# A change to a kernel

A Trainium2 kernel in Tile. Each change is traced through the code before it is run; then its result is given, and at the end why.

## The inputs

From the reference program:

~~~python
D_MODEL = 2048
BATCH = 1
SEQ = 256
DEPTH = 1
S5_WIDTH = D_MODEL // 2
S5_GROUP = 16
S5_GROUPS = S5_WIDTH // S5_GROUP
S5_STATE = 64
S5_DT_MIN = 0.001
S5_DT_MAX = 0.1
DN_HEADS = 8
DN_DK = 128
DN_DV = 128
DN_QK_WIDTH = DN_HEADS * DN_DK
DN_V_WIDTH = DN_HEADS * DN_DV
DN_CONV = 4
DN_CHUNK = 64
DN_DT_MIN = 0.001
DN_DT_MAX = 0.1
FFN_DIM = 5632
FFN_CONV = 3
NORM_EPS = 1e-6
OFF_U = S5_WIDTH
OFF_QKV = OFF_U + 2 * DN_QK_WIDTH + DN_V_WIDTH
OFF_Z = OFF_QKV + DN_V_WIDTH
OFF_BETA = OFF_Z + DN_HEADS
OFF_ALPHA = OFF_BETA + DN_HEADS
OFF_GS = OFF_ALPHA + D_MODEL
N_IN = OFF_GS + D_MODEL
SPLITS = [OFF_U, OFF_QKV, OFF_Z, OFF_BETA, OFF_ALPHA, OFF_GS]
kernel_name = "hybrid_s5_gdn_convffn"
~~~

The reference program's inputs, by name, type and shape:

~~~text
x: float32 [1, 256, 2048]
mix_norm_w: float32 [1, 2048]
w_in: float32 [1, 2048, 9232]
s5_log_dt: float32 [1, 64]
s5_a_re: float32 [1, 64, 64]
s5_a_im: float32 [1, 64, 64]
s5_b_re: float32 [1, 64, 64, 16]
s5_b_im: float32 [1, 64, 64, 16]
s5_c_re: float32 [1, 64, 16, 64]
s5_c_im: float32 [1, 64, 16, 64]
s5_d: float32 [1, 1024]
s5_glu_w: float32 [1, 1024, 4096]
dn_conv_w: float32 [1, 4, 3072]
dn_a_log: float32 [1, 8]
dn_dt_bias: float32 [1, 8]
dn_norm_w: float32 [1, 128]
dn_proj_w: float32 [1, 1024, 2048]
w_out: float32 [1, 2048, 2048]
ffn_norm_w: float32 [1, 2048]
ffn_up: float32 [1, 2048, 11264]
ffn_conv_w: float32 [1, 3, 11264]
ffn_down: float32 [1, 5632, 2048]
final_norm_w: float32 [2048]
~~~

## The kernel

This version passes the check below. Parts that the changes do not touch are left out, as marked.

~~~python
import math
from contextlib import ExitStack
import numpy as np
import concourse.bass as bass
import concourse.tile as tile
from concourse import mybir
from concourse._compat import with_exitstack
F32 = mybir.dt.float32
F32R = mybir.dt.float32r
AF = mybir.ActivationFunctionType
ALU = mybir.AluOpType
AX = mybir.AxisListType
PSUM = bass.MemoryType.PSUM
T = 256
D = 2048
KD = D // 128
S5W = 1024
NCT = S5W // 128
NQ = 32
M2 = T // 2
H = 8
DK = 128
FF = 5632
NFF = FF // 128
EPS = 1e-6
MAGIC = 1.5 * 2.0 ** 23
TWO_PI = 2.0 * math.pi
C1 = 6.28125
C2 = 1015.0 / 524288.0
C3 = float(np.float32(TWO_PI - C1 - C2))
PI_IN = 3.1415925
TURN = 6.2831850
RATES = (1.7, 0.8, 1.2, 2.0)
EVAC = 2500
WARM = 8
NORM = (2.3, 2.3)
STEPS = (2, 3, 4)
_C = {}
def _consts():
    cols = []
    off = 0
    def add(name, a):
        nonlocal off
        _C[name] = (off, off + a.shape[1])
        off += a.shape[1]
        cols.append(a.astype(np.float32))
    p = np.arange(128)
    r = p % 64
    par = p // 64
    c = np.arange(64)
    same = par[:, None] == par[None, :]
    add("ident", np.eye(128))
    add("e4", (p % 32 == 0)[:, None])
    add("sel", (p[:, None] % 16 == np.arange(16)[None, :]) & (p[:, None] < 32))
    first = off
    add("pw", np.stack([np.full(128, 0.5)] * 4 + [np.full(128, -0.5)] * 4, 1))
    add("i2", (r[:, None] == c[None, :]))
    add("neg", np.where(c[None, :] >= r[:, None], 0.0, -1e30))
    add("m1", ((r[:, None] % 2 == 0) & (c[None, :] == r[:, None] + 1)))
    for b in (2, 4, 8, 16, 32):
        rb, cb = r[:, None] // b, c[None, :] // b
        add(f"m{b}", (rb % 2 == 1) & (cb == rb - 1))
    second = off
    add("tri", (p[:, None] <= p[None, :]) & same)
    add("suf", (p[:, None] > p[None, :]) & same)
    add("par0", np.repeat((par == 0)[:, None], 128, 1))
    add("par1", np.repeat((par == 1)[:, None], 128, 1))
    add("same", same)
    return first, second, np.ascontiguousarray(np.concatenate(cols, 1))
NCONST_A, NCONST_B, _CONST = _consts()
_W = (128, 9, 264, 96)
COLS = [(sum(_W[:i]), sum(_W[:i + 1])) for i in range(4)]
NCOL_A, NCOL_B, NCOL = (COLS[i][1] for i in (1, 2, 3))
def f32(ap):
    return ap.bitcast(F32)
@with_exitstack
def hybrid_trunk(ctx: ExitStack, tc: tile.TileContext, x, x_t, cols, s5_bc, w_in, s5_glu_w, dn_a_log, dn_dt_bias,
                 dn_proj_w, w_out, ffn_up, ffn_down, final_norm_w, consts, out):
    nc = tc.nc
    V, A, G, PE, SP = nc.vector, nc.scalar, nc.gpsimd, nc.tensor, nc.sync
    x, out = x[0], out[0]
    w_in, glu_w, dn_proj_w, w_out = w_in[0], s5_glu_w[0], dn_proj_w[0], w_out[0]
    ffn_up, ffn_down = ffn_up[0], ffn_down[0]
    base = ctx.enter_context(tc.tile_pool(name="base", bufs=1))
    wp = ctx.enter_context(tc.tile_pool(name="wp", bufs=2))
    ev = ctx.enter_context(tc.tile_pool(name="ev", bufs=2))
    pmm = ctx.enter_context(tc.tile_pool(name="pmm", bufs=4, space=PSUM))
    paux = ctx.enter_context(tc.tile_pool(name="paux", bufs=4, space=PSUM))
    def aux():
        return paux.tile([128, 512], F32, tag="aux", name="aux")
# ... lines 91 to 94 left out
    def load(w, kc, kk, c0, ncol):
        wr = wp.tile([128, kk, ncol], F32, tag="wr", name="wr", bufs=3)
        with tc.high_priority(offset=3000):
            SP.dma_start(wr, w[kc * 128:(kc + kk) * 128, c0:c0 + ncol].rearrange("(k p) c -> p k c", p=128))
        return wr
    def load_split(w, kc, kk, c0, ncol):
        wr = ahead.pop(0) if ahead else load(w, kc, kk, c0, ncol)
        parts = []
        hk = kk // 2
        for i in range(2):
# ... lines 105 to 107 left out
            wh = pool.tile([128, hk, ncol], F32R, tag="wh", name="wh", bufs=nb)
            wl = pool.tile([128, hk, ncol], F32R, tag="wl", name="wl", bufs=nb)
# ... lines 110 to 114 left out
    def bank():
        return pmm.tile([128, 512], F32, tag="mm", name="mm")
    def stream(w, kt, c0, ncol, acts, on_tile, first_ct=None, halves=True, bank=bank):
        nt = ncol // 128
        ct0 = c0 // 128 if first_ct is None else first_ct
        kk = min(kt, 1024 // ncol)
        ps = [bank() for _ in range(nt)]
        for kc in range(0, kt, kk):
            for k, (wh, wl) in enumerate(load_split(w, kc, kk, c0, ncol)):
                kg = kc + k
                first, last = kg == 0, kg == kt - 1
                for j in range(nt):
                    cs = slice(j * 128, (j + 1) * 128)
                    if halves:
                        PE.matmul(ps[j], wh[:, cs], acts[:, kg, :], start=first, stop=False)
                    else:
                        PE.matmul(ps[j][:, :T], wh[:, cs], acts[:, kg, :T], start=first, stop=False)
                        PE.matmul(ps[j][:, :T], wh[:, cs], acts[:, kg, T:], start=False, stop=False)
                    PE.matmul(ps[j][:, :T], wl[:, cs], acts[:, kg, :T], start=False, stop=last)
            yield
        for j in range(nt):
            on_tile(ct0 + j, ps[j])
    def stream_tok(w, kt, c0, acts, on_block, col0=None, tail=0):
        ps = [bank() for _ in range(2)]
        def mms(kc, wt, h):
            for k, (wh, wl) in enumerate(wt):
                kg = kc + k
                hi = acts[:, kg, 128 * h:128 * (h + 1)]
                lo = acts[:, kg, T + 128 * h:T + 128 * (h + 1)]
                PE.matmul(ps[h], hi, wh, start=(kg == 0), stop=False)
                PE.matmul(ps[h], hi, wl, start=False, stop=False)
                PE.matmul(ps[h], lo, wh, start=False, stop=(kg == kt - 1))
# ... lines 147 to 160 left out
    def evac(ps, dst):
        tmp = ev.tile([128, T], F32, tag="evt", name="evt")
        A.copy(tmp, ps[:, T:])
        V.tensor_tensor(dst, ps[:, :T], tmp, op=ALU.add)
    def split(src, hi, lo):
        A.copy(hi, src)
        V.tensor_tensor(lo, src, f32(hi), op=ALU.subtract)
    def chain(*gens):
        for g in gens:
            yield from g
    def blocks(w, kt, c0, c1, acts, on_tile, first_ct=None, halves=True):
        for c in range(c0, c1, 256):
            yield from stream(w, kt, c, 256, acts, on_tile,
                              None if first_ct is None else first_ct + (c - c0) // 128, halves)
    def blocks_tok(w, kt, c0, c1, acts, on_block):
        for c in range(c0, c1, 512):
            yield from stream_tok(w, kt, c, acts, on_block, c - c0)
    later = []
    def defer(steps, f):
        later.append([steps, f])
    def drive(main, aux_gen=None, rate=1.0):
        acc = 0.0
        for _ in main:
            due = [e for e in later if e[0] <= 1]
            later[:] = [[n - 1, f] for n, f in later if n > 1]
            for _, f in due:
                f()
            if aux_gen is not None:
                acc += rate
                while acc >= 1.0:
                    acc -= 1.0
                    next(aux_gen, None)
    def drain(gen):
        for _ in gen:
            pass
    pcol = base.tile([128, NCOL_B], F32, name="pcol")
    cmix, cd, cff = (pcol[:, a:b] for a, b in COLS[:3])
    cff = cff.rearrange("p (k c) -> p k c", k=3)
    cst = base.tile([128, NCONST_A], F32, name="cst")
    half_pi = base.tile([128, 1], F32, name="half_pi")
    mh = base.tile([128, 2], F32, name="mh")
    rs = base.tile([128, 2], F32, name="rs")
    rb = base.tile([128, T], F32, name="rb")
    hbuf = base.tile([128, KD, 2 * T], F32R, tag="h", name="h1")
    p1stack = ExitStack()
    p1 = p1stack.enter_context(tc.tile_pool(name="p1", bufs=1))
    xt = p1.tile([128, KD, T], F32, tag="g16a", name="xt")
    xv = x_t.rearrange("(k p) t -> p k t", p=128)
    def C(name):
        a, b = _C[name]
        return cst[:, a:b]
    ident = C("ident")
    V.memset(half_pi, math.pi / 2)
    V.memset(mh, -0.5)
    p2stack = ExitStack()
    p2 = p2stack.enter_context(tc.tile_pool(name="p2", bufs=1))
    kq = p2.tile([128, 2, 4, 4, 2, 64], F32, name="kq")
    vv = p2.tile([128, 4, 4, 2, 64], F32, name="vv")
    zt = p2.tile([128, 4, 4, 2, 64], F32, name="zt")
    ustack = ExitStack()
    u = ustack.enter_context(tc.tile_pool(name="up", bufs=1)).tile([128, NCT, 2, M2], F32, name="u")
    s5stack = ExitStack()
    s5 = s5stack.enter_context(tc.tile_pool(name="s5", bufs=1))
    prm = s5.tile([128, NCOL - NCOL_B], F32, name="prm")
    lr, li, ldt = prm[:, :32], prm[:, 32:64], prm[:, 64:96]
    with tc.high_priority(offset=10000):
        last = None
        def then(dst, src):
            nonlocal last
            if last is None:
                last = SP.dma_start(dst, src)
            else:
                with tc.issue_after(last.ins):
                    last = SP.dma_start(dst, src)
        def then_w(k, n=2):
            nonlocal last
            if n == 2:
                ahead.append(wp.tile([128, 2, 512], F32, tag="wr", name="wr", bufs=3))
            then(ahead[-1][:, k % 2:k % 2 + n], w_in[k * 128:(k + n) * 128, :512].rearrange("(k p) c -> p k c", p=128))
        ahead.append(wp.tile([128, 2, 512], F32, tag="wr", name="wr", bufs=3))
        then_w(0, 1)
        then(xt[:, 0:2], xv[:, 0:2])
        then(pcol[:, :NCOL_A], cols[:, :NCOL_A])
        then_w(1, 1)
        then(prm, cols[:, NCOL_B:])
        then(xt[:, 2:4], xv[:, 2:4])
        then_w(2)
        then(xt[:, 4:6], xv[:, 4:6])
        then_w(4)
        then(xt[:, 6:8], xv[:, 6:8])
        then_w(6)
        then(xt[:, 8:12], xv[:, 8:12])
        then_w(8)
        then(cst, consts[:, :NCONST_A])
        then(xt[:, 12:16], xv[:, 12:16])
        then(pcol[:, NCOL_A:], cols[:, NCOL_A:NCOL_B])
    scr0 = s5.tile([128, 4096], F32, tag="scr", name="scr0")
    pos = [0]
    def sl(n, *dims):
        a = scr0[:, pos[0]:pos[0] + n]
        pos[0] += n
        return a
    eb, dt, lrdt, mag, th = (sl(32) for _ in range(5))
    ones = zt.rearrange("p n h g s -> p (n h g s)")[:, :128]
# ... lines 265 to 269 left out
    G.tensor_tensor(dt, eb, ldt, op=ALU.pow)
    def split_x(k):
        w = cmix[:, 96 + k:97 + k]
        A.activation(hbuf[:, k, :T], xt[:, k], AF.Copy, scale=w)
        V.scalar_tensor_tensor(hbuf[:, k, T:], xt[:, k], w, f32(hbuf[:, k, :T]), op0=ALU.mult, op1=ALU.subtract)
    def warm_up():
        ps = aux()
        for _ in range(WARM):
            PE.matmul(ps[:, :128], ones, ones, start=True, stop=True)
    warm_up()
    def norm_x():
        ps = aux()
        for k in range(KD):
            split_x(k)
            if k % 2:
                A.activation(sqx[:, T * (k - 1):T * (k + 1)], xt[:, k - 1:k + 1].rearrange("p k t -> p (k t)"), AF.Square)
            if k % 4 == 3:
                for j in range(4):
                    PE.matmul(ps[32 * j:32 * j + 32, :T], ones[:, :32], sqx[:, T * (k - 3 + j):T * (k - 2 + j)], start=(k == 3),
                              stop=(k == KD - 1), skip_group_check=True, tile_position=(0, 32 * j))
            if k == 5:
                V.tensor_tensor(lrdt, lr, dt, op=ALU.mult)
                V.tensor_tensor(th, li, dt, op=ALU.mult)
                recent["mag"] = G.tensor_tensor(mag, eb, lrdt, op=ALU.pow)
            yield
        with tc.high_priority(offset=1000):
            V.tensor_copy(tot, ps[:, :T])
        ps = aux()
        for h in range(2):
            PE.matmul(ps[:, h:h + 1], tot[:, 128 * h:128 * (h + 1)], C("e4"), start=True, stop=True)
        with tc.high_priority(offset=1000):
            V.tensor_scalar(rs, ps[:, :2], 1.0 / D, EPS, op0=ALU.mult, op1=ALU.add)
            recent["rs"] = G.tensor_tensor(rs, rs, mh, op=ALU.pow)
        yield
        with tc.high_priority(offset=1000):
            for h in range(2):
                A.activation(dg0[:, 128 * h:128 * (h + 1)], ident, AF.Copy, scale=rs[:, h:h + 1])
        ps = aux()
        PE.matmul(ps[:, :T], ones, dg0, start=True, stop=True)
        recent["rb"] = A.copy(rb, ps[:, :T])
        while not waiting:
            yield
        for ct, ps in waiting:
            on_u(ct, ps)
        yield
    bx = s5.tile([128, NCT, 2, 2, 128], F32, name="bx")
    ct_ = s5.tile([128, 4, NCT, 128], F32, name="ct")
    ht = s5.tile([128, NCT, 128], F32, name="ht")
    lo_t = s5.tile([128, NQ, 16], F32, name="lo_t")
    hi_t = s5.tile([128, NQ, 8], F32, name="hi_t")
    col = s5.tile([128, 5, NQ], F32, name="col")
    us = s5.tile([128, NCT, 2, M2], F32, name="us")
    def s5_prep():
        bn = s5.tile([128, 2, NQ, 16], F32, tag="X", name="bn")
        SP.dma_start(bn.rearrange("p i q h -> p i (q h)"), s5_bc[:, :2])
        n0, hl, ll = sl(32), sl(32), sl(32)
        V.tensor_scalar(n0, th, 1.0 / TWO_PI, MAGIC, op0=ALU.mult, op1=ALU.add)
        V.tensor_scalar(n0, n0, MAGIC, None, op0=ALU.subtract)
        V.scalar_tensor_tensor(hl, n0, -C1, th, op0=ALU.mult, op1=ALU.add)
        V.scalar_tensor_tensor(hl, n0, -C2, hl, op0=ALU.mult, op1=ALU.add)
# ... lines 330 to 337 left out
        V.tensor_scalar(nk, nk, MAGIC, None, op0=ALU.subtract)
# ... lines 339 to 342 left out
        V.tensor_tensor(ang, hk, lk, op=ALU.add)
# ... lines 344 to 349 left out
        A.activation(cs, ab, AF.Sin, bias=half_pi, scale=-1.0)
# ... lines 351 to 373 left out
        V.tensor_tensor(den, lr, lr, op=ALU.mult)
        V.tensor_tensor(t0, li, li, op=ALU.mult)
        V.tensor_tensor(den, den, t0, op=ALU.add)
        V.reciprocal(den, den)
        yield
        V.tensor_tensor(cr, nr, lr, op=ALU.mult)
        V.tensor_tensor(t0, ai, li, op=ALU.mult)
        V.tensor_tensor(cr, cr, t0, op=ALU.add)
        V.tensor_tensor(cr, cr, den, op=ALU.mult)
        V.tensor_tensor(ci, ai, lr, op=ALU.mult)
        V.tensor_tensor(t0, nr, li, op=ALU.mult)
        V.tensor_tensor(ci, ci, t0, op=ALU.subtract)
        V.tensor_tensor(ci, ci, den, op=ALU.mult)
        yield
        t1 = s5.tile([128, NQ, 16], F32, tag="tmp", name="t1", bufs=2)
        t2 = s5.tile([128, NQ, 16], F32, tag="tmp", name="t2", bufs=2)
        def cmul(o, i, f_re, f_im):
            fr = f_re[:, :, None].to_broadcast([128, NQ, 16])
            fi = f_im[:, :, None].to_broadcast([128, NQ, 16])
            V.tensor_tensor(t1, i[0], fr, op=ALU.mult)
            V.tensor_tensor(t2, i[1], fi, op=ALU.mult)
            V.tensor_tensor(o[0], t1, t2, op=ALU.subtract)
            yield
            V.tensor_tensor(t1, i[0], fi, op=ALU.mult)
            V.tensor_tensor(t2, i[1], fr, op=ALU.mult)
            V.tensor_tensor(o[1], t1, t2, op=ALU.add)
            yield
# ... lines 401 to 404 left out
        bm = p1.tile([128, 2, NQ, 2, 2, 16], F32, tag="g16a", name="bm")
# ... lines 406 to 411 left out
        for _ in range(STEPS[0]):
# ... lines 413 to 422 left out
        cn = s5.tile([128, 2, NQ, 16], F32, tag="tab", name="cn")
# ... lines 424 to 431 left out
        for q0 in range(0, NQ, 16):
            q = slice(q0, q0 + 16)
            t1 = s5.tile([128, 16, 32], F32, tag="tmp", name="t1", bufs=2)
            t2 = s5.tile([128, 16, 32], F32, tag="tmp", name="t2", bufs=2)
# ... lines 436 to 446 left out
        ps = aux()
# ... lines 448 to 458 left out
    def s5_tile(c):
        scr = s5.tile([128, 4, 1024], F32, tag="scr", name="scr")
        av, bv, zv, wv = (scr[:, i, :].rearrange("p (q i m) -> p q i m", q=4, i=2) for i in range(4))
        tab = s5.tile([128, 2, 4, M2], F32, tag="tab", name="tab")
        tn = s5.tile([128, 4, 8, 16], F32, tag="tmp", name="tn", bufs=2)
        rn = s5.tile([128, 4, 8, 16], F32, tag="tmp", name="rn", bufs=2)
# ... lines 465 to 467 left out
        V.tensor_scalar(rn, tn, MAGIC, None, op0=ALU.add)
        V.scalar_tensor_tensor(tn, rn, MAGIC, tn, op0=ALU.subtract, op1=ALU.subtract)
# ... lines 470 to 493 left out
        X = s5.tile([128, 2, 4, M2 + 1], F32, tag="X", name="X")
# ... lines 495 to 502 left out
        ps = aux()
# ... lines 504 to 515 left out
    def s5_all():
        yield from s5_prep()
        for c in range(NCT):
            yield from s5_tile(c)
    def on_u(ct, ps):
        with tc.high_priority(offset=EVAC):
            V.tensor_tensor(u[:, ct].rearrange("p e m -> p m e"), ps[:, :T].rearrange("p (m e) -> p m e", e=2),
                            rb.rearrange("p (m e) -> p m e", e=2), op=ALU.mult)
        if ct % 4 == 3:
            cs = slice(ct - 3, ct + 1)
            for s in range(2):
                for b in range(2):
                    for e in range(2):
                        pr = 2 * s + b
                        G.dma_start(us[64 * b + 32 * e:64 * b + 32 * e + 32, cs, s, :], u[32 * pr:32 * pr + 32, cs, e, :])
    waiting = []
    def on_u_late(ct, ps):
        waiting.append((ct, ps))
    def chunked(t, hd):
        return t[:, :, hd % 4, hd // 4, :]
    def by_chunk(ap):
        return ap.rearrange("p (n s) -> p n s", n=4)
    def on_qkv(ct, ps):
        c = ct - 8
        pad = ev.tile([128, 3 + T], F32, tag="pad", name="pad")
        G.memset(pad[:, :3], 0.0)
        with tc.high_priority(offset=EVAC):
            V.tensor_tensor(pad[:, 3:], ps[:, :T], rb, op=ALU.mult)
        acc = ev.tile([128, T], F32, tag="cacc", name="cacc")
        A.activation(acc, pad[:, 3:], AF.Copy, scale=cmix[:, 72 + c:73 + c])
        for k in (2, 1, 0):
            V.scalar_tensor_tensor(acc, pad[:, k:k + T], cmix[:, 24 * k + c:24 * k + c + 1], acc, op0=ALU.mult, op1=ALU.add)
        A.activation(chunked(kq[:, 1 - c // 8] if c < 16 else vv, c % 8), by_chunk(acc), AF.Silu)
    def on_z(ct, ps):
        tmp = ev.tile([128, T], F32, tag="evt", name="evt")
        with tc.high_priority(offset=EVAC):
            V.tensor_tensor(tmp, ps[:, :T], rb, op=ALU.mult)
        A.activation(chunked(zt, ct - 32), by_chunk(tmp), AF.Silu)
    nx = norm_x()
    for _ in range(4):
        next(nx)
    s5g = chain(nx, s5_all())
    drive(stream(w_in, KD, 0, 512, hbuf, on_u_late, halves=False), nx, NORM[0])
    drive(stream(w_in, KD, 512, 256, hbuf, on_u, halves=False, bank=aux), nx, NORM[1])
    drain(nx)
    drive(stream(w_in, KD, 768, 256, hbuf, on_u, halves=False), s5g, RATES[0])
    drive(blocks(w_in, KD, 1024, 4096, hbuf, on_qkv, halves=False), s5g, RATES[1])
    drive(blocks(w_in, KD, 4096, 5120, hbuf, on_z, halves=False), s5g, RATES[2])
    g1 = p1.tile([128, 2, D], F32, tag="g16a", name="g1")
    def gate(dst):
        def f(c0, h, ps):
            recent["sig"] = A.activation(dst[:, h, c0:c0 + 512], ps, AF.Sigmoid, scale=rs[:, h:h + 1])
        return f
    drive(blocks_tok(w_in, KD, 5136, 7184, hbuf, gate(g1)), s5g, RATES[2])
    drain(s5g)
    s5stack.close()
    rstack = ExitStack()
    rp_ = rstack.enter_context(tc.tile_pool(name="rp", bufs=1, side="right"))
    ys5 = rp_.tile([128, NCT, 2 * T], F32R, name="ys5")
    ydn = rp_.tile([128, H, 2 * T], F32R, name="ydn")
    g2 = rp_.tile([128, 2, D], F32, name="g2")
    with tc.issue_after(recent["sig"].ins):
        for c in range(NCT):
            y = ev.tile([128, T], F32, tag="cacc", name="yg")
# ... lines 580 to 582 left out
    dn = p2stack.enter_context(tc.tile_pool(name="dn", bufs=1))
    gt = dn.tile([128, 16], F32, name="gt")
    bt = dn.tile([128, 16], F32, name="bt")
    eg = dn.tile([128, 4, 16], F32, name="eg")
    neg_eg = dn.tile([128, 16], F32, name="neg_eg")
    dtab = dn.tile([128, 16, 64], F32, name="dtab")
    st = dn.tile([128, 2, 4, 128], F32, name="st")
    cst2 = dn.tile([128, NCONST_B - NCONST_A], F32, name="cst2")
    sums = dn.tile([128, 4, 128], F32, tag="vn", name="sums")
    same = dn.tile([128, 128], F32, tag="sq", name="same", bufs=2)
    vec = dn.tile([128, 2, H], F32, name="vec")
    SP.dma_start(cst2, consts[:, NCONST_A:NCONST_B])
    SP.dma_start(sums.rearrange("p i n -> p (i n)"), consts[:, NCONST_B:NCONST_B + 512])
    SP.dma_start(same, consts[:, NCONST_B + 512:])
    SP.dma_start(vec[:, 0], dn_a_log[0:1].to_broadcast([128, H]))
    SP.dma_start(vec[:, 1], dn_dt_bias[0:1].to_broadcast([128, H]))
    def K(name):
        a, b = _C[name]
        return cst2[:, a - NCONST_A:b - NCONST_A]
    def stream_ba():
        ps = bank()
        wr = wp.tile([128, KD, 16], F32, tag="wr", name="wr", bufs=3)
        SP.dma_start(wr, w_in[:, 5120:5136].rearrange("(k p) c -> p k c", p=128))
        for kc in range(0, KD, 4):
            wb = wp.tile([128, 4, 128], F32R, tag="wh", name="wb", bufs=4)
            G.memset(f32(wb[:, :, 32:]), 0.0)
            split(wr[:, kc:kc + 4], wb[:, :, :16], wb[:, :, 16:32])
            for k in range(4):
                PE.matmul(ps, wb[:, k, :], hbuf[:, kc + k, :], start=(kc + k == 0), stop=(kc + k == KD - 1))
            yield
        recent["ba"] = ps
    def decays(ps):
        bap = ev.tile([128, T], F32, tag="cacc", name="bap")
        A.copy(bap[:32], ps[:32, T:])
        V.tensor_tensor(bap[:32], ps[:32, :T], bap[:32], op=ALU.add)
        V.tensor_tensor(bap[:32], bap[:32], rb[:32], op=ALU.mult)
        for _ in range(STEPS[1]):
            yield
        na = dn.tile([128, 1, H], F32, name="na")
        A.activation(na[:, 0], vec[:, 0], AF.Exp)
        pt = aux()
        for n in range(4):
            for g in range(2):
                PE.matmul(pt[64 * g:64 * g + 64, 16 * n:16 * (n + 1)], bap[:32, 64 * n:64 * n + 64], C("sel")[:32], start=True, stop=True)
        pv = pt[:, :64].rearrange("p (n s e) -> p n s e", n=4, s=2)
        w = dn.tile([128, 16, 4, H], F32, tag="o", name="w", bufs=2)
        xa, m, ab, e, s, s2, p, t, b = (w[:, i] for i in range(9))
        A.activation(b, pv[:, :, 0, :], AF.Exp, scale=-1.0)
        V.tensor_scalar(b, b, 1.0, None, op0=ALU.add)
        V.tensor_tensor(xa, pv[:, :, 1, :], vec[:, 1:2].to_broadcast([128, 4, H]), op=ALU.add)
        V.tensor_scalar(m, xa, 0.0, None, op0=ALU.max)
        V.scalar_tensor_tensor(ab, xa, -1.0, xa, op0=ALU.mult, op1=ALU.max)
        A.activation(e, ab, AF.Exp, scale=-1.0)
        V.tensor_scalar(t, e, 2.0, None, op0=ALU.add)
        V.reciprocal(t, t)
        V.tensor_tensor(s, e, t, op=ALU.mult)
        V.tensor_tensor(s2, s, s, op=ALU.mult)
# ... lines 640 to 642 left out
        V.scalar_tensor_tensor(p, p, 1.0, s, op0=ALU.add, op1=ALU.mult)
        V.scalar_tensor_tensor(m, p, 2.0, m, op0=ALU.mult, op1=ALU.add)
        g4, b4 = (a.rearrange("p (n h) -> p n h", n=4) for a in (gt, bt))
        for g in range(2):
            r, hs = slice(64 * g, 64 * g + 64), slice(4 * g, 4 * g + 4)
            V.reciprocal(b4[r], b[r, :, hs])
            V.scalar_tensor_tensor(g4[r], m[r, :, hs], -1.0, na[r, :, hs].to_broadcast([64, 4, 4]), op0=ALU.mult, op1=ALU.mult)
        for _ in range(STEPS[2]):
            yield
        pc = aux()
        for i in range(4):
            PE.matmul(pc[:, 16 * i:16 * (i + 1)], sums[:, i, :], gt, start=True, stop=True)
        gc = dn.tile([128, 16], F32, name="gc")
        A.activation(eg.rearrange("p i n -> p (i n)"), pc[:, :64], AF.Exp)
        V.tensor_copy(gc, pc[:, :16])
        V.tensor_scalar(neg_eg, eg[:, 0], -1.0, None, op0=ALU.mult)
        for q in range(2):
            gb = gc[:, 8 * q:8 * q + 8, None].to_broadcast([128, 8, 64])
            dg = dn.tile([128, 8, 64], F32, tag="vs", name="dg", bufs=2)
            V.tensor_tensor(dg, K("i2")[:, None, :].to_broadcast([128, 8, 64]), gb, op=ALU.mult)
            yield
            pd = aux()
            PE.matmul(pd, same, dg.rearrange("p h c -> p (h c)"), start=True, stop=True)
            t = dn.tile([128, 8, 64], F32, tag="o", name="t", bufs=2)
            V.tensor_tensor(t, pd.rearrange("p (h c) -> p h c", h=8), gb, op=ALU.subtract)
            V.tensor_tensor(t, t, K("neg")[:, None, :].to_broadcast([128, 8, 64]), op=ALU.add)
            A.activation(dtab[:, 8 * q:8 * q + 8], t, AF.Exp)
    def h4(ap):
        return ap.rearrange("p (h c) -> p h c", h=4)
    def bc4(ap, n):
        return ap[:, :, None].to_broadcast([ap.shape[0], 4, n])
    def cat(ap):
        return ap.rearrange("p h c -> p (h c)")
    held = {}
    def dn_pre(n):
        i4 = slice(4 * n, 4 * n + 4)
        sm = dn.tile([128, 6, 8], F32, tag="sm", name="sm", bufs=4)
        ssq, rp, brk, f_ = (sm[:, i] for i in range(4))
        ke = dn.tile([128, 4, 128], F32, tag="ke", name="ke", bufs=3)
        for i in range(2):
            ps = aux()
            for h in range(4):
                PE.transpose(ps[:, 128 * h:128 * (h + 1)], kq[:, i, n, h].rearrange("p g s -> p (g s)"), ident)
            sq = dn.tile([128, 128], F32, tag="sq", name="sq", bufs=2)
            for h in range(4):
                A.activation(sq, ps[:, 128 * h:128 * (h + 1)], AF.Square, accum_out=ssq[:, 4 * i + h:4 * i + h + 1])
            if i == 0:
                V.tensor_tensor(ke, h4(ps), bc4(eg[:, 1, i4], 128), op=ALU.mult)
            yield
        V.tensor_scalar(ssq, ssq, EPS, None, op0=ALU.add)
# ... lines 693 to 695 left out
        yield
        ps = aux()
        for h in range(4):
            for g in range(2):
                PE.matmul(ps[64 * g:64 * g + 64, 128 * h:128 * (h + 1)], kq[:, 0, n, h, g], kq[:, :, n, h, g],
                          start=True, stop=True)
        par = n % 2
        tm = dn.tile([128, 4, 64], F32, tag=f"tm{par}", name="tm")
        at = dn.tile([128, 4, 64], F32, tag="at", name="at", bufs=3)
        xm = dn.tile([128, 4, 64], F32, tag="xm", name="xm", bufs=3)
        nm = dn.tile([128, 4, 64], F32, tag=f"nm{par}", name="nm")
        pm = dn.tile([128, 4, 64], F32, tag=f"pm{par}", name="pm")
        psv = ps.rearrange("p (h i s) -> p h i s", h=4, i=2)
        V.tensor_tensor(tm, dtab[:, i4], bc4(brk[:, :4], 64), op=ALU.mult)
        V.tensor_tensor(tm, psv[:, :, 0], tm, op=ALU.mult)
        V.tensor_tensor(at, psv[:, :, 1], dtab[:, i4], op=ALU.mult)
        yield
        def cb(name):
            return K(name)[:, None, :].to_broadcast([128, 4, 64])
        def mm(lhs, rhs):
            ps = aux()
            for h in range(4):
                for g in range(2):
                    r = slice(64 * g, 64 * g + 64)
                    PE.matmul(ps[r, 64 * h:64 * (h + 1)], lhs[r, h, :], rhs[r, h, :], start=True, stop=True)
            return h4(ps[:, :256])
        V.tensor_tensor(xm, tm, cb("m1"), op=ALU.mult)
        V.tensor_tensor(xm, cb("i2"), xm, op=ALU.subtract)
        V.transpose(cat(nm), cat(xm))
        yield
        for b in (2, 4, 8, 16, 32):
            V.tensor_tensor(pm, mm(tm, nm), cb(f"m{b}"), op=ALU.mult)
            yield
            if b < 32:
                V.tensor_tensor(nm, nm, mm(xm, pm), op=ALU.subtract)
                V.transpose(cat(xm), cat(nm))
            else:
                done = V.tensor_tensor(xm, xm, mm(pm, xm), op=ALU.subtract)
            yield
        with tc.issue_after(done.ins):
            V.tensor_scalar(f_[:, :4], rp[:, 4:], DK ** -0.5, None, op0=ALU.mult)
        vs = dn.tile([128, 4, 128], F32, tag="vs", name="vs", bufs=2)
        ps = aux()
        for h in range(4):
            PE.transpose(ps[:, 128 * h:128 * (h + 1)], vv[:, n, h].rearrange("p g s -> p (g s)"), ident)
        V.tensor_tensor(vs, h4(ps), bc4(rp[:, :4], 128), op=ALU.mult)
        held[n] = sm, ke, at, xm, vs
        yield
    rows = [slice(64 * g, 64 * g + 64) for g in range(2)]
    def dn_loop(n):
        sm, ke, at, xm, vs = held.pop(n)
        _, rp, brk, f_, so, tt = (sm[:, i] for i in range(6))
        o = dn.tile([128, 4, 128], F32, tag="o", name="o", bufs=2)
        vn = dn.tile([128, 4, 128], F32, tag="vn", name="vn")
        first = n == 0
        if not first:
            ps = aux()
            for h in range(4):
                for g in range(2):
                    PE.matmul(ps[rows[g], 128 * h:128 * (h + 1)], kq[:, 0, n, h, g], st[:, g, h], start=True, stop=True)
            for h in range(4):
                V.scalar_tensor_tensor(vs[:, h], ps[:, 128 * h:128 * (h + 1)], neg_eg[:, 4 * n + h:4 * n + h + 1],
                                       vs[:, h], op0=ALU.mult, op1=ALU.add)
            ps = aux()
            for h in range(4):
                for g in range(2):
                    PE.matmul(ps[rows[g], 128 * h:128 * (h + 1)], kq[:, 1, n, h, g], st[:, g, h], start=True, stop=True)
            for h in range(4):
                A.activation(o[:, h], ps[:, 128 * h:128 * (h + 1)], AF.Copy, scale=eg[:, 0, 4 * n + h:4 * n + h + 1])
            yield
        ps = aux()
        for h in range(4):
            for g in range(2):
                PE.matmul(ps[rows[g], 128 * h:128 * (h + 1)], xm[rows[g], h, :], vs[rows[g], h, :], start=True, stop=True)
        V.tensor_tensor(vn, h4(ps), bc4(brk[:, :4], 128), op=ALU.mult)
        yield
        if n < 3:
            pss = [aux() for _ in range(2)]
            for h in range(4):
                for g in range(2):
                    PE.matmul(pss[g][:, 128 * h:128 * (h + 1)], ke[rows[g], h, :], vn[rows[g], h, :], start=True, stop=True)
            for g in range(2):
                if first:
                    A.copy(st[:, g], h4(pss[g]))
                else:
                    for h in range(4):
                        V.scalar_tensor_tensor(st[:, g, h], st[:, g, h], eg[:, 2 + g, 4 * n + h:4 * n + h + 1],
                                               pss[g][:, 128 * h:128 * (h + 1)], op0=ALU.mult, op1=ALU.add)
            yield
        ps = aux()
        for h in range(4):
            for g in range(2):
                PE.matmul(ps[rows[g], 128 * h:128 * (h + 1)], at[rows[g], h, :], vn[rows[g], h, :], start=True, stop=True)
        if first:
            A.copy(o, h4(ps))
        else:
            V.tensor_tensor(o, h4(ps), o, op=ALU.add)
        yield
        sq = dn.tile([128, 128], F32, tag="sq", name="sq", bufs=2)
        for h in range(4):
            A.activation(sq, o[:, h], AF.Square, accum_out=so[:, h:h + 1])
        V.tensor_tensor(tt[:, :4], f_[:, :4], f_[:, :4], op=ALU.mult)
        V.scalar_tensor_tensor(so[:, :4], so[:, :4], 1.0 / DK, tt[:, :4], op0=ALU.mult, op1=ALU.mult)
        V.tensor_scalar(so[:, :4], so[:, :4], EPS, None, op0=ALU.add)
        G.tensor_tensor(tt[:, :4], so[:, :4], K("pw")[:, 4:], op=ALU.pow)
        yield
        yield
        with tc.issue_after(recent["split"].ins):
            V.tensor_tensor(tt[:, :4], tt[:, :4], f_[:, :4], op=ALU.mult)
        V.tensor_tensor(o, o, bc4(tt[:, :4], 128), op=ALU.mult)
        ps = aux()
        for h in range(4):
            PE.transpose(ps[:, 128 * h:128 * (h + 1)], o[:, h, :], ident)
        y = dn.tile([128, 4, 2, 64], F32, tag="vn", name="y")
        V.scalar_tensor_tensor(y, ps.rearrange("p (h g s) -> p h g s", h=4, g=2), cd[:, 8:9], zt[:, n], op0=ALU.mult, op1=ALU.mult)
        hi, lo = (ydn[:, :, t + 64 * n:t + 64 * n + 64].rearrange("p (g h) s -> p h g s", g=2) for t in (0, T))
        split(y, hi, lo)
        yield
    def together(*gens):
        gens = list(gens)
        while gens:
            for g in list(gens):
                if next(g, StopIteration) is StopIteration:
                    gens.remove(g)
                else:
                    yield
    def dn_loops():
        for n in range(4):
            while n not in held:
                yield
            yield from dn_loop(n)
    def dn_all():
        yield from together(chain(dn_pre(0), dn_pre(2)), chain(dn_pre(1), dn_pre(3)), dn_loops())
    def on_a(c0, h, ps):
        g = g1[:, h, c0:c0 + 512]
        V.tensor_tensor(g, g, ps, op=ALU.mult)
    def on_b(c0, h, ps):
        tmp = ev.tile([128, 512], F32, tag="wide", name="wide", bufs=1)
        A.activation(tmp, ps, AF.Sigmoid)
        g = g1[:, h, c0:c0 + 512]
        V.tensor_tensor(g, g, tmp, op=ALU.mult)
    drive(stream_ba())
    dng = chain(decays(recent["ba"]), dn_all())
    drive(chain(blocks_tok(w_in, KD, 7184, 9232, hbuf, gate(g2)), blocks_tok(glu_w, 8, 0, D, ys5, on_a),
                blocks_tok(glu_w, 8, D, 2 * D, ys5, on_b)), dng, RATES[3])
    drain(dng)
    p2stack.close()
    mg = p1stack.enter_context(tc.tile_pool(name="mgp", bufs=1)).tile([128, KD, 2 * T], F32R, name="mg")
    def on_dp(c0, h, ps):
        g, m = g2[:, h, c0:c0 + 512], g1[:, h, c0:c0 + 512]
        V.tensor_tensor(g, g, ps, op=ALU.mult)
        V.tensor_tensor(m, m, g, op=ALU.add)
        def turn_over():
            pt = aux()
            for j in range(4):
                PE.transpose(pt[:, 128 * j:128 * (j + 1)], g1[:, h, c0 + 128 * j:c0 + 128 * (j + 1)], ident)
            c = c0 // 128
            split(h4(pt), mg[:, c:c + 4, 128 * h:128 * (h + 1)], mg[:, c:c + 4, T + 128 * h:T + 128 * (h + 1)])
        defer(1 + h, turn_over)
    drive(blocks_tok(dn_proj_w, 8, 0, D, ydn, on_dp))
    rstack.close()
    fs = ctx.enter_context(tc.tile_pool(name="fs", bufs=1, side="right"))
    x1 = fs.tile([128, 2, D], F32, name="x1")
    h2 = base.tile([128, KD, 2 * T], F32R, tag="h", name="h2")
    ssx = fs.tile([128, 2, 4], F32, name="ssx")
    rr = fs.tile([128, 4], F32, name="rr")
    r2b = fs.tile([128, T], F32, name="r2b")
    ones = fs.tile([128, 128], F32, name="ones")
    fnw = fs.tile([128, D], F32, name="fnw")
    sqs = fs.tile([128, 512], F32, name="sqs")
    V.memset(ones, 1.0)
    for h in range(2):
        SP.dma_start(x1[:, h, :], x[h * 128:(h + 1) * 128, :])
    def residual(c0, h, ps):
        b = c0 // 512
        xs = x1[:, h, c0:c0 + 512]
        V.tensor_tensor(xs, ps, xs, op=ALU.add)
        A.activation(sqs, xs, AF.Square, accum_out=ssx[:, h, b:b + 1])
    def on_out(c0, h, ps):
        residual(c0, h, ps)
        def turn_over():
            pt = aux()
            for j in range(4):
                PE.transpose(pt[:, 128 * j:128 * (j + 1)], x1[:, h, c0 + 128 * j:c0 + 128 * (j + 1)], ident)
            for j in range(4):
                ct = c0 // 128 + j
                w = cmix[:, 112 + ct:113 + ct]
                hi = h2[:, ct, 128 * h:128 * (h + 1)]
                A.activation(hi, pt[:, 128 * j:128 * (j + 1)], AF.Copy, scale=w)
                V.scalar_tensor_tensor(h2[:, ct, T + 128 * h:T + 128 * (h + 1)], pt[:, 128 * j:128 * (j + 1)], w, f32(hi), op0=ALU.mult, op1=ALU.subtract)
        defer(1 + h if c0 < D - 512 else 1, turn_over)
    def token_scale(h):
        V.tensor_reduce(rr[:, h:h + 1], ssx[:, h, :], axis=AX.X, op=ALU.add)
        V.tensor_scalar(rr[:, h:h + 1], rr[:, h:h + 1], 1.0 / D, EPS, op0=ALU.mult, op1=ALU.add)
        G.tensor_tensor(rr[:, 2 + h:3 + h], rr[:, h:h + 1], mh[:, :1], op=ALU.pow)
    for c in range(0, D, 512):
        drive(stream_tok(w_out, KD, c, mg, on_out))
    dg = fs.tile([128, 2, 128], F32, name="dg")
    def scale_all():
        for h in range(2):
            token_scale(h)
        for h in range(2):
            V.tensor_scalar(dg[:, h, :], ident, rr[:, 2 + h:3 + h], None, op0=ALU.mult)
    def spread():
        pt = aux()
        PE.matmul(pt[:, :T], ones, dg.rearrange("p h c -> p (h c)"), start=True, stop=True)
        V.tensor_copy(r2b, pt[:, :T])
# ... lines 903 to 905 left out
    fl = ctx.enter_context(tc.tile_pool(name="fl", bufs=1))
    ac = fl.tile([128, NFF, 2 * T], F32R, name="ac")
    def conv3(ct, ps, dst):
        pad = ev.tile([128, 3 + T], F32, tag="pad", name="pad")
        G.memset(pad[:, :2], 0.0)
        tmp = ev.tile([128, T], F32, tag="evt", name="evt")
        evac(ps, tmp)
        V.tensor_tensor(pad[:, 2:2 + T], tmp, r2b, op=ALU.mult)
        A.activation(dst, pad[:, 2:2 + T], AF.Copy, scale=cff[:, 2, ct:ct + 1])
        for k in (1, 0):
            V.scalar_tensor_tensor(dst, pad[:, k:k + T], cff[:, k, ct:ct + 1], dst, op0=ALU.mult, op1=ALU.add)
    sil = {}
    def on_up(ct, ps):
        if ct < NFF:
            a = fl.tile([128, T], F32, tag="upa", name="upa", bufs=4)
            conv3(ct, ps, a)
            A.activation(a, a, AF.Silu)
            sil[ct] = a
        else:
            v = ev.tile([128, T], F32, tag="cacc", name="upv")
            conv3(ct, ps, v)
            V.tensor_tensor(v, sil.pop(ct - NFF), v, op=ALU.mult)
            split(v, ac[:, ct - NFF, :T], ac[:, ct - NFF, T:])
# ... lines 929 to 949 left out
        drive(stream_tok(ffn_down, NFF, c, ac, on_down, tail=3 if c == D - 512 else 0))
_INS = ["x", "x_t", "cols", "s5_bc", "w_in", "s5_glu_w", "dn_a_log", "dn_dt_bias", "dn_proj_w", "w_out", "ffn_up",
# ... lines 952 to 954 left out
    def by_row(v):
        return v.reshape(-1, 128).T
    def by_pair(v):
        return v.reshape(NQ, 128).T
    def by_state(v):
        return v.reshape(NQ, 2, 64, 16).transpose(1, 2, 0, 3).reshape(128, 1, NQ * 16)
# ... lines 961 to 971 left out
def kernel(**inputs):
# ... lines 973 to 978 left out
    for name, a in lay_out(inputs).items():
        arrays[f"in_{name}_dram"] = a
        args.append(nc.dram_tensor(f"in_{name}_dram", a.shape, _mybir.dt.from_np(a.dtype), kind="ExternalInput").ap())
    args.append(nc.dram_tensor("out_0_dram", (1, T, D), F32, kind="ExternalOutput").ap())
# ... lines 983 to 987 left out
~~~

## The check

Each version is built for the chip and then run in the instruction-level simulator with its race detector on. The run must end, and the outputs must be finite and agree with the reference within bounds. A version can fail by a data race, a semaphore race, a deadlock, NaN or inf, wrong values, a read of memory that it has not written, or a refusal by the build. The simulator fills memory that was never written with NaN and refuses most reads of bytes that still belong to an earlier tile. Tile gives a tile its slot at its first write; tiles of one tag take their slots in the order in which the code first writes them, while other ready work may be reordered; a deadlock over slots is found when the kernel is built. The race detector takes semaphore waits and drains, with what follows from them, as order. Queue order serves between TensorE's matmuls and transposes, except in the row-tile case below; on another engine it does not order a compute instruction's write after an earlier compute instruction's read, whatever the distance. It also counts as data races, when nothing orders them, two engines on one PSUM bank and 32-partition quadrant, reads included; two matmuls from different row tiles of one tiling mode into one bank and quadrant; and two Pool instructions in which different Q7 cores both read or both write the same 16 partitions, the cores being counted from each operand's start partition. A wait on an engine's compute instruction covers its earlier compute instructions. Most reads of SBUF or PSUM bytes last written under another tensor's name are refused, padding included.

## Change 1, to the kernel above

~~~diff
--- before.py
+++ after.py
@@ -30,11 +30,11 @@
 C3 = float(np.float32(TWO_PI - C1 - C2))
 PI_IN = 3.1415925
 TURN = 6.2831850
-RATES = (1.7, 0.8, 1.2, 2.0)
+RATES = (1.7, 0.8, 1.2, 3.0)
 EVAC = 2500
 WARM = 8
-NORM = (2.3, 2.3)
-STEPS = (2, 3, 4)
+NORM = (2.3, 2.0)
+STEPS = (2, 4, 5, 3)
 _C = {}
 def _consts():
     cols = []
@@ -58,8 +58,8 @@
     add("neg", np.where(c[None, :] >= r[:, None], 0.0, -1e30))
     add("m1", ((r[:, None] % 2 == 0) & (c[None, :] == r[:, None] + 1)))
     for b in (2, 4, 8, 16, 32):
-        rb, cb = r[:, None] // b, c[None, :] // b
-        add(f"m{b}", (rb % 2 == 1) & (cb == rb - 1))
+        e = p % 32 // b * 2
+        add(f"m{b}", c[None, :] // b == e[:, None] + 1)
     second = off
     add("tri", (p[:, None] <= p[None, :]) & same)
     add("suf", (p[:, None] > p[None, :]) & same)
@@ -193,9 +193,8 @@
     def drain(gen):
         for _ in gen:
             pass
-    pcol = base.tile([128, NCOL_B], F32, name="pcol")
-    cmix, cd, cff = (pcol[:, a:b] for a, b in COLS[:3])
-    cff = cff.rearrange("p (k c) -> p k c", k=3)
+    pcol = base.tile([128, NCOL_A], F32, name="pcol")
+    cmix, cd = (pcol[:, a:b] for a, b in COLS[:2])
     cst = base.tile([128, NCONST_A], F32, name="cst")
     half_pi = base.tile([128, 1], F32, name="half_pi")
     mh = base.tile([128, 2], F32, name="mh")
@@ -240,7 +239,7 @@
         ahead.append(wp.tile([128, 2, 512], F32, tag="wr", name="wr", bufs=3))
         then_w(0, 1)
         then(xt[:, 0:2], xv[:, 0:2])
-        then(pcol[:, :NCOL_A], cols[:, :NCOL_A])
+        then(pcol, cols[:, :NCOL_A])
         then_w(1, 1)
         then(prm, cols[:, NCOL_B:])
         then(xt[:, 2:4], xv[:, 2:4])
@@ -253,7 +252,6 @@
         then_w(8)
         then(cst, consts[:, :NCONST_A])
         then(xt[:, 12:16], xv[:, 12:16])
-        then(pcol[:, NCOL_A:], cols[:, NCOL_A:NCOL_B])
     scr0 = s5.tile([128, 4096], F32, tag="scr", name="scr0")
     pos = [0]
     def sl(n, *dims):
@@ -294,13 +292,16 @@
             yield
         with tc.high_priority(offset=1000):
             V.tensor_copy(tot, ps[:, :T])
+        for _ in range(2):
+            yield
         ps = aux()
         for h in range(2):
             PE.matmul(ps[:, h:h + 1], tot[:, 128 * h:128 * (h + 1)], C("e4"), start=True, stop=True)
         with tc.high_priority(offset=1000):
             V.tensor_scalar(rs, ps[:, :2], 1.0 / D, EPS, op0=ALU.mult, op1=ALU.add)
             recent["rs"] = G.tensor_tensor(rs, rs, mh, op=ALU.pow)
-        yield
+        for _ in range(3):
+            yield
         with tc.high_priority(offset=1000):
             for h in range(2):
                 A.activation(dg0[:, 128 * h:128 * (h + 1)], ident, AF.Copy, scale=rs[:, h:h + 1])
@@ -556,8 +557,7 @@
         next(nx)
     s5g = chain(nx, s5_all())
     drive(stream(w_in, KD, 0, 512, hbuf, on_u_late, halves=False), nx, NORM[0])
-    drive(stream(w_in, KD, 512, 256, hbuf, on_u, halves=False, bank=aux), nx, NORM[1])
-    drain(nx)
+    drive(stream(w_in, KD, 512, 256, hbuf, on_u, halves=False, bank=aux), s5g, NORM[1])
     drive(stream(w_in, KD, 768, 256, hbuf, on_u, halves=False), s5g, RATES[0])
     drive(blocks(w_in, KD, 1024, 4096, hbuf, on_qkv, halves=False), s5g, RATES[1])
     drive(blocks(w_in, KD, 4096, 5120, hbuf, on_z, halves=False), s5g, RATES[2])
@@ -589,7 +589,7 @@
     st = dn.tile([128, 2, 4, 128], F32, name="st")
     cst2 = dn.tile([128, NCONST_B - NCONST_A], F32, name="cst2")
     sums = dn.tile([128, 4, 128], F32, tag="vn", name="sums")
-    same = dn.tile([128, 128], F32, tag="sq", name="same", bufs=2)
+    same = ev.tile([128, 128], F32, tag="pad", name="same")
     vec = dn.tile([128, 2, H], F32, name="vec")
     SP.dma_start(cst2, consts[:, NCONST_A:NCONST_B])
     SP.dma_start(sums.rearrange("p i n -> p (i n)"), consts[:, NCONST_B:NCONST_B + 512])
@@ -625,7 +625,7 @@
             for g in range(2):
                 PE.matmul(pt[64 * g:64 * g + 64, 16 * n:16 * (n + 1)], bap[:32, 64 * n:64 * n + 64], C("sel")[:32], start=True, stop=True)
         pv = pt[:, :64].rearrange("p (n s e) -> p n s e", n=4, s=2)
-        w = dn.tile([128, 16, 4, H], F32, tag="o", name="w", bufs=2)
+        w = dn.tile([128, 16, 4, H], F32, tag="o", name="w")
         xa, m, ab, e, s, s2, p, t, b = (w[:, i] for i in range(9))
         A.activation(b, pv[:, :, 0, :], AF.Exp, scale=-1.0)
         V.tensor_scalar(b, b, 1.0, None, op0=ALU.add)
@@ -663,7 +663,7 @@
             yield
             pd = aux()
             PE.matmul(pd, same, dg.rearrange("p h c -> p (h c)"), start=True, stop=True)
-            t = dn.tile([128, 8, 64], F32, tag="o", name="t", bufs=2)
+            t = dn.tile([128, 8, 64], F32, tag="o", name="t")
             V.tensor_tensor(t, pd.rearrange("p (h c) -> p h c", h=8), gb, op=ALU.subtract)
             V.tensor_tensor(t, t, K("neg")[:, None, :].to_broadcast([128, 8, 64]), op=ALU.add)
             A.activation(dtab[:, 8 * q:8 * q + 8], t, AF.Exp)
@@ -674,6 +674,11 @@
     def cat(ap):
         return ap.rearrange("p h c -> p (h c)")
     held = {}
+    rows = [slice(64 * g, 64 * g + 64) for g in range(2)]
+    tbs = [dn.tile([128, 4, 128], F32, name=f"tb{i}") for i in range(2)]
+    xbs = [dn.tile([128, 4, 128], F32, name=f"xb{i}") for i in range(3)]
+    for t in tbs + xbs:
+        G.memset(t, 0.0)
     def dn_pre(n):
         i4 = slice(4 * n, 4 * n + 4)
         sm = dn.tile([128, 6, 8], F32, tag="sm", name="sm", bufs=4)
@@ -683,7 +688,7 @@
             ps = aux()
             for h in range(4):
                 PE.transpose(ps[:, 128 * h:128 * (h + 1)], kq[:, i, n, h].rearrange("p g s -> p (g s)"), ident)
-            sq = dn.tile([128, 128], F32, tag="sq", name="sq", bufs=2)
+            sq = ev.tile([128, 128], F32, tag="pad", name="sq")
             for h in range(4):
                 A.activation(sq, ps[:, 128 * h:128 * (h + 1)], AF.Square, accum_out=ssq[:, 4 * i + h:4 * i + h + 1])
             if i == 0:
@@ -700,37 +705,67 @@
                 PE.matmul(ps[64 * g:64 * g + 64, 128 * h:128 * (h + 1)], kq[:, 0, n, h, g], kq[:, :, n, h, g],
                           start=True, stop=True)
         par = n % 2
-        tm = dn.tile([128, 4, 64], F32, tag=f"tm{par}", name="tm")
+        tb, xb = tbs[par], xbs[n % 3]
         at = dn.tile([128, 4, 64], F32, tag="at", name="at", bufs=3)
-        xm = dn.tile([128, 4, 64], F32, tag="xm", name="xm", bufs=3)
-        nm = dn.tile([128, 4, 64], F32, tag=f"nm{par}", name="nm")
-        pm = dn.tile([128, 4, 64], F32, tag=f"pm{par}", name="pm")
+        tm = dn.tile([128, 4, 64], F32, tag=f"nm{par}", name="tm")
         psv = ps.rearrange("p (h i s) -> p h i s", h=4, i=2)
         V.tensor_tensor(tm, dtab[:, i4], bc4(brk[:, :4], 64), op=ALU.mult)
         V.tensor_tensor(tm, psv[:, :, 0], tm, op=ALU.mult)
+        for g in range(2):
+            A.copy(tb[rows[g], :, 64 * g:64 * g + 64], tm[rows[g]])
         V.tensor_tensor(at, psv[:, :, 1], dtab[:, i4], op=ALU.mult)
         yield
         def cb(name):
             return K(name)[:, None, :].to_broadcast([128, 4, 64])
+        def transpose_nm():
+            xm = ev.tile([128, 4, 64], F32, tag="cacc", name="xm")
+            V.transpose(cat(xm), cat(nm))
+            for g in range(2):
+                A.copy(xb[rows[g], :, 64 * g:64 * g + 64], xm[rows[g]])
+        def even(t, b):
+            return t.rearrange("p h (j t b) -> p h j t b", t=2, b=b)[:, :, :, 0]
         def mm(lhs, rhs):
             ps = aux()
             for h in range(4):
-                for g in range(2):
-                    r = slice(64 * g, 64 * g + 64)
-                    PE.matmul(ps[r, 64 * h:64 * (h + 1)], lhs[r, h, :], rhs[r, h, :], start=True, stop=True)
-            return h4(ps[:, :256])
+                PE.matmul(ps[32 * h:32 * h + 32, :128], lhs[:, h], rhs[:, h], start=True, stop=True, tile_position=(0, 32 * h))
+            return ps[:, :128]
+        def turned(t):
+            ps = aux()
+            PE.transpose(ps[:, :128], t, ident)
+            return ps[:, :128]
+        xm = ev.tile([128, 4, 64], F32, tag="cacc", name="xm")
         V.tensor_tensor(xm, tm, cb("m1"), op=ALU.mult)
         V.tensor_tensor(xm, cb("i2"), xm, op=ALU.subtract)
+        nm = dn.tile([128, 4, 64], F32, tag=f"nm{par}", name="nm")
         V.transpose(cat(nm), cat(xm))
+        for g in range(2):
+            A.copy(xb[rows[g], :, 64 * g:64 * g + 64], xm[rows[g]])
         yield
         for b in (2, 4, 8, 16, 32):
-            V.tensor_tensor(pm, mm(tm, nm), cb(f"m{b}"), op=ALU.mult)
+            ne = dn.tile([128, 4, 32], F32, tag=f"pm{par}", name="ne")
+            A.copy(ne.rearrange("p h (j b) -> p h j b", b=b), even(nm, b))
+            pt = ev.tile([128, 128], F32, tag="evt", name="pt")
+            V.tensor_tensor(pt.rearrange("p (g i) -> p g i", g=2), mm(ne, tb).rearrange("p (g i) -> p g i", g=2),
+                            K(f"m{b}")[:, None, :].to_broadcast([128, 2, 64]), op=ALU.mult)
+            yield
+            pm = dn.tile([128, 4, 32], F32, tag=f"pm{par}", name="pm")
+            A.copy(cat(pm), turned(pt))
             yield
             if b < 32:
-                V.tensor_tensor(nm, nm, mm(xm, pm), op=ALU.subtract)
-                V.transpose(cat(xm), cat(nm))
+                qt = ev.tile([128, 128], F32, tag="evt", name="qt")
+                A.copy(qt, mm(pm, xb))
+                yield
+                V.tensor_tensor(even(nm, b), even(nm, b), turned(qt).rearrange("p (h j b) -> p h j b", h=4, b=b), op=ALU.subtract)
+                transpose_nm()
             else:
-                done = V.tensor_tensor(xm, xm, mm(pm, xm), op=ALU.subtract)
+                ps = aux()
+                for h in range(4):
+                    for g in range(2):
+                        PE.matmul(ps[64 * g:64 * g + 32, 32 * h:32 * h + 32], pm[rows[g], h], xb[rows[g], h, 64 * g + 32:64 * g + 64],
+                                  start=True, stop=True)
+                for g in range(2):
+                    done = V.tensor_scalar(xb[64 * g:64 * g + 32, :, 64 * g + 32:64 * g + 64],
+                                           ps[64 * g:64 * g + 32, :128].rearrange("p (h c) -> p h c", h=4), -1.0, None, op0=ALU.mult)
             yield
         with tc.issue_after(done.ins):
             V.tensor_scalar(f_[:, :4], rp[:, 4:], DK ** -0.5, None, op0=ALU.mult)
@@ -739,13 +774,12 @@
         for h in range(4):
             PE.transpose(ps[:, 128 * h:128 * (h + 1)], vv[:, n, h].rearrange("p g s -> p (g s)"), ident)
         V.tensor_tensor(vs, h4(ps), bc4(rp[:, :4], 128), op=ALU.mult)
-        held[n] = sm, ke, at, xm, vs
-        yield
-    rows = [slice(64 * g, 64 * g + 64) for g in range(2)]
+        held[n] = sm, ke, at, xb, vs
+        yield
     def dn_loop(n):
-        sm, ke, at, xm, vs = held.pop(n)
+        sm, ke, at, xb, vs = held.pop(n)
         _, rp, brk, f_, so, tt = (sm[:, i] for i in range(6))
-        o = dn.tile([128, 4, 128], F32, tag="o", name="o", bufs=2)
+        o = dn.tile([128, 4, 128], F32, tag="o", name="o")
         vn = dn.tile([128, 4, 128], F32, tag="vn", name="vn")
         first = n == 0
         if not first:
@@ -765,8 +799,7 @@
             yield
         ps = aux()
         for h in range(4):
-            for g in range(2):
-                PE.matmul(ps[rows[g], 128 * h:128 * (h + 1)], xm[rows[g], h, :], vs[rows[g], h, :], start=True, stop=True)
+            PE.matmul(ps[:, 128 * h:128 * (h + 1)], xb[:, h], vs[:, h], start=True, stop=True)
         V.tensor_tensor(vn, h4(ps), bc4(brk[:, :4], 128), op=ALU.mult)
         yield
         if n < 3:
@@ -791,15 +824,15 @@
         else:
             V.tensor_tensor(o, h4(ps), o, op=ALU.add)
         yield
-        sq = dn.tile([128, 128], F32, tag="sq", name="sq", bufs=2)
+        sq = ev.tile([128, 128], F32, tag="pad", name="sq")
         for h in range(4):
             A.activation(sq, o[:, h], AF.Square, accum_out=so[:, h:h + 1])
         V.tensor_tensor(tt[:, :4], f_[:, :4], f_[:, :4], op=ALU.mult)
         V.scalar_tensor_tensor(so[:, :4], so[:, :4], 1.0 / DK, tt[:, :4], op0=ALU.mult, op1=ALU.mult)
         V.tensor_scalar(so[:, :4], so[:, :4], EPS, None, op0=ALU.add)
         G.tensor_tensor(tt[:, :4], so[:, :4], K("pw")[:, 4:], op=ALU.pow)
-        yield
-        yield
+        for _ in range(STEPS[3]):
+            yield
         with tc.issue_after(recent["split"].ins):
             V.tensor_tensor(tt[:, :4], tt[:, :4], f_[:, :4], op=ALU.mult)
         V.tensor_tensor(o, o, bc4(tt[:, :4], 128), op=ALU.mult)
@@ -862,8 +895,10 @@
     r2b = fs.tile([128, T], F32, name="r2b")
     ones = fs.tile([128, 128], F32, name="ones")
     fnw = fs.tile([128, D], F32, name="fnw")
+    cff = fs.tile([128, 3, 88], F32, name="cff")
     sqs = fs.tile([128, 512], F32, name="sqs")
     V.memset(ones, 1.0)
+    SP.dma_start(cff.rearrange("p k c -> p (k c)"), cols[:, NCOL_A:NCOL_B])
     for h in range(2):
         SP.dma_start(x1[:, h, :], x[h * 128:(h + 1) * 128, :])
     def residual(c0, h, ps):
~~~

### Trace

1. Hunks in order.
- `RATES[3]` 2.0→3.0, `NORM[1]` 2.3→2.0, `STEPS` longer: pacing of the generators.
- Masks `m2..m32` redefined for a transposed, compacted layout; width stays 64.
- `pcol` shrinks to `NCOL_A`=137; `cff` leaves `base`; its DMA is removed.
- `norm_x` gains 2 yields after the `tot` copy and 2 more after `rs`.
- The second `drive` steps `s5g` instead of `nx`; `drain(nx)` goes.
- `same`, `sq` move to `ev` tag "pad" (2 slots); tag "o" drops to 1 slot.
- New `tbs` (2) and `xbs` (3), [128,4,128], zeroed on GpSimd.
- `dn_pre`: inversion rewritten; `tm` shares tag `nm{par}`; `xm` in "cacc", `pt`/`qt` in "evt", `ne`/`pm` in `pm{par}`; aux banks.
- `dn_loop` multiplies by `xb` with K=128.
- `cff` becomes an `fs` tile [128,3,88] with its own DMA.

2. Is `hbuf` still split before use? `next(nx)` four times gives k=0..3. First stream: kk=1024//512=2, 8 yields, int(8×2.3)=18 steps; total 22. The k loop takes steps 1..16, unchanged. After trip 1, 6 steps are done (k≤5) and trip 2 needs k=2,3; the lead holds.

3. Is `rb` written before `on_u` reads it? Step 17 copies `tot`; 18 idles; 19 issues the e4 matmuls and `rs`; 20, 21 idle; step 22 issues `A.copy(rb, ...)` and yields in `while not waiting`. The first stream then ends and fills `waiting` with ct 0..3. Second stream: kk=4, 4 yields, 8 steps. Step 23, after its first trip, runs `on_u` for ct 0..3; step 24 passes into `s5_prep`. The stream's own `on_u(4)`, `on_u(5)` come after trip 4, and `on_u(7)` later, so `us` reads written `u`.

4. Does dropping `drain(nx)` deadlock aux slots? The second stream holds 2 of 4 aux banks while 7 steps of `s5_prep` run. Its only printed `ps = aux()` stands at line 447, behind at least seven yields (two printed, `cmul`, `STEPS[0]`, the q0 loop); parts are left out. A single extra bank fits in the 2 free ones. `drain(s5g)` still completes the chain.

5. `cff`: columns 137:401 are 264 = 3×88, matching the tile. `conv3` reads `cff[:, k, ct]`, ct<88, after the DMA written into the same tile. Closed.

6. Tag "pad", 2 slots. `same` holds one until the q=1 `pd` matmul in `decays`. `dng` chains `decays` before `dn_all`, so every `sq` is written later in program order. Each `sq` is written and finished within one segment, no yield inside. Size 512 B is below `pad`'s 1036 B.

7. Tag "o", 1 slot. Order: `w`, `t`(q0), `t`(q1), `o`(0..3). `w`'s last printed readers are `V.reciprocal(b4[r], b[...])` and the `g4` line, before the `STEPS[2]` yields. `t` is read by the `dtab` Exp at once. `dn_loops` runs the loops one after another, and `o(n)` is last read by the transposes. No tile waits on a later reader.

8. Tag `nm{par}`, 1 slot. `tm` is read by the two `tb` copies and by `V.tensor_tensor(xm, tm, cb("m1"))`; `nm` is first written afterwards by `V.transpose(cat(nm), cat(xm))`, whose input is `xm`. `nm(n)` is last read by the b=32 `ne` copy; `tm(n+2)` follows in the same chain. Tag `pm{par}`: `ne` is read by `mm(ne, tb)` before `pm` is written; `pm` is read by its matmuls before the next `ne`.

9. Tag "evt", 2 slots, two chains. A chain holds `pt` across one yield, releases it at `turned(pt)`, then takes `qt`, released at `turned(qt)`. At most one per chain is live, total 2. `gate`, `on_a`, `on_b` use no "evt". Tag "cacc": `xm` lives inside one segment; `bap` is finished in `decays`. Aux banks in the new code are read in the segment that writes them.

10. Is `xb` overwritten too early? n=3 reuses `xbs[0]`. Segments of `dn_pre`: 2+1+1+1+1+4×4+3+1 = 26 by printed yields. Chain 0 sets `held[0]` in round 26; `dn_loops`, third in that round, starts `dn_loop(0)`; `first` skips the state block, so `PE.matmul(..., xb[:, h], vs[:, h])` is traced in round 26. `dn_pre(3)` first writes `xb` in its 6th segment, round 32. The write is traced after the read, and Tile adds the wait. `tbs[par]` is used by one chain alone.

11. Values. Per head, T[r,c] is `tm`, X the inverse of the upper part, N=Xᵀ in `nm`. `tb` and `xb` are block diagonal over g; off-blocks stay zero from the memset.
- `ne[(g,r),h,e]` = N[r, even column e]. `mm(ne, tb)` gives out[(h,e),(g,i)] = Σ_r N[r,e]·T[r,i], the transpose of the old `mm(tm, nm)` on even columns.
- Mask: partition p has e=p%32, true column block (e//b)×2; kept i have block +1. That equals the old odd-row, cb=rb−1 mask. For b=2, e=3: column 5, block 2, i∈{6,7}. For b=32: block 0, i in 32..63.
- `turned(pt)` gives P[(g,i),(h,e)] = `pm`. `mm(pm, xb)` gives Σ_i P[i,e]·X[i,c]; turned, (XᵀP)[c,e], the old `mm(xm, pm)`, subtracted from `even(nm, b)` in matching (h,j,b) order. Old P is zero in odd columns, so nothing is lost.
- For b≤16 N is block diagonal in 32×32, so the DVE block transpose is exact, and the copy rewrites the whole 64×64 block, clearing the stale upper-right from n=0 when n=3 reuses it.
- b=32: out[e,c] = Σ_i P[i,e]·X[i,32+c]; the old X there is zero, so −1× the product is right; columns below 32 get zero since P rows lie in 32..63.
- `dn_loop`: out[(g,c),d] = Σ X_g[r,c]·vs[(g,r),d], as before.

12. PSUM rules. `mm` writes quadrant h from one row tile with `tile_position=(0, 32*h)`, matching the output's start partition as the Trainium skill, "TensorE: Matmul & The Clock Gate", requires. All 128 partitions × 128 columns are written before the read. In b=32, g=0 writes quadrant 0 and g=1 quadrant 2: different row tiles, different quadrants. Every matmul has start=True and nothing accumulates, so cleared bits do no harm. Only partitions 0:32 and 64:96 are read, both by VectorE. Each new bank has one reading engine.

13. Operands. `even(nm,b)` has three free dims; one PSUM input per DVE op; SBUF inputs start at partition 0 or match at 64. The five memsets write distinct tiles from partition 0, each core on its own 16 partitions.

14. Space in `dn`, per partition: +10240 (`tb`,`xb`), −2048 (tm0/1), −3072 (xm), −1024 (pm halved), −1024 (sq), −2048 (o) = +1024; `base` −1056. Net −32 B in that phase; in the `fs` phase `cff` +1056 cancels it.

15. No fault was found in the printed lines. The riskiest new access is the reuse of `xbs[0]` by `dn_pre(3)`, closed by `dn_loop(0)`'s `xb[:, h]` matmul being traced in round 26. A residual risk lies in slot order under the new pacing through unprinted lines. The version is expected to pass.

Verdict before the run: it passes the check (chance of passing: 77 in 100).

### Result

The version passed the check.

## Why change 1 passed

A near version deadlocked:

~~~text
DeadlockException: Deadlock detected!
Tile xm_5200 (needed by I-5201, InstTensorTensor from kernel.py::738) is waiting for a slot of tag 'cacc' of pool 'ev' (bufs=2); all of that tag's slots are held by tm_5155, tm_5172.
Tile wh_7428 (needed by I-7430, InstTensorCopy from kernel.py::111) is waiting for a slot of tag 'wh' (without tag= or offset=, a tile's tag is its name) of pool 'wp' (bufs=4); all of that tag's slots are held by wh_7384, wh_7388, wh_7406, wh_7410.
[cut]
~~~

From that version to this one:

~~~diff
--- before.py
+++ after.py
@@ -31,9 +31,9 @@
 PI_IN = 3.1415925
 TURN = 6.2831850
-RATES = (1.7, 0.8, 1.2, 2.0)
+RATES = (1.7, 0.8, 1.2, 3.0)
 EVAC = 2500
 WARM = 8
 NORM = (2.3, 2.0)
-STEPS = (2, 3, 4, 2)
+STEPS = (2, 4, 5, 3)
 _C = {}
 def _consts():
@@ -708,6 +708,5 @@
         tb, xb = tbs[par], xbs[n % 3]
         at = dn.tile([128, 4, 64], F32, tag="at", name="at", bufs=3)
-        nm = dn.tile([128, 4, 64], F32, tag=f"nm{par}", name="nm")
-        tm = ev.tile([128, 4, 64], F32, tag="cacc", name="tm")
+        tm = dn.tile([128, 4, 64], F32, tag=f"nm{par}", name="tm")
         psv = ps.rearrange("p (h i s) -> p h i s", h=4, i=2)
         V.tensor_tensor(tm, dtab[:, i4], bc4(brk[:, :4], 64), op=ALU.mult)
@@ -738,4 +737,5 @@
         V.tensor_tensor(xm, tm, cb("m1"), op=ALU.mult)
         V.tensor_tensor(xm, cb("i2"), xm, op=ALU.subtract)
+        nm = dn.tile([128, 4, 64], F32, tag=f"nm{par}", name="nm")
         V.transpose(cat(nm), cat(xm))
         for g in range(2):
~~~

The tightest place is slot order in `dn_pre`, where `together` interleaves two chains segment by segment. `tm` is written before a `yield` and read again after it, by `V.tensor_tensor(xm, tm, cb("m1"), op=ALU.mult)`.

In the near version `tm` came from `ev` tag "cacc", which has 2 slots. `dn_pre(0)` and `dn_pre(1)` each took one and kept it across the yield. The first `xm` also needs a "cacc" slot, and each `tm` is released only after the instruction that writes its chain's `xm`. The message says this: `xm_5200` (I-5201) waits for 'cacc', held by `tm_5155` and `tm_5172`, likely the `tm` of n=0 and n=1. The `wh_7428` wait is likely downstream. Tile found the cycle while building, so no program existed.

The rule is Tile's slot rule, and the message agrees with it: a tile gets its slot at its first write, and a holder frees it only after its last use, here the last read of `tm`.

The passing line is `tm = dn.tile([128, 4, 64], F32, tag=f"nm{par}", name="tm")`. Each chain holds `tm` in its own slot. `nm` takes that slot at `V.transpose(cat(nm), cat(xm))`, which is traced after the last read of `tm` and does not read it. Every `xm` is written and read within one segment, so "cacc" is free across the yields of `dn_pre`. The pacing constants also differ; their separate effect is not run.

On a chip. No chip run of this version is shown, and a pass in the simulator leaves that open.

The trace in hindsight. Steps 8 and 9 decided it: `tm` sits in `nm{par}` and is last read before `nm` is written, and `xm` lives inside one segment. Step 10 miscounts: the printed yields of `dn_pre` give 2+1+1+1+4×4+3+1 = 25 segments, not 26. By them `held[0]` is set and the `xb[:, h]` matmul is traced in round 25 (step 15 repeats 26), and `dn_pre(3)` first writes `xb` in its 5th segment, round 30; the read still comes before the write. Step 4 rested on left-out lines of `s5_prep`, step 10 on the printed yields of `dn_pre` alone, step 7 on the printed readers of `w`. The pass settles the doubt over slot order under the new pacing, the reuse of `xbs[0]` and the space sum. Step 15 ranked `xbs[0]` as riskiest; the near version shows the "cacc" slots were the place that broke.

To carry over. When a tile in interleaved generators is moved to a shared tag, count how many chains hold a slot of that tag across a `yield`, and check that the instruction releasing each holder does not itself need a new slot of the same tag.
